# A change to a kernel

A Trainium2 kernel in Tile. Each change is traced through the code before it is run; then its result is given, and at the end why.

## The inputs

From the reference program:

~~~python
D_MODEL = 2048
BATCH = 1
SEQ = 512
DEPTH = 2
D_MIX = D_MODEL
HEAD_DIM = 128
N_HEADS_A = 8
N_HEADS_B = 8
D_A = N_HEADS_A * HEAD_DIM
D_B = N_HEADS_B * HEAD_DIM
IDX_HEADS = 16
IDX_DIM = 64
TOPK_MAX = 256
Q_BLOCK = 128
RET_CHUNK = 128
N_BUCKETS = 32
MAX_EXACT = 16
MAX_DISTANCE = 128
ROPE_BASE = 10000.0
EPS = 1e-6
IN_SIZES = (D_A, HEAD_DIM, HEAD_DIM, D_A, IDX_HEADS * IDX_DIM, IDX_DIM, IDX_HEADS, D_B, D_B, D_B, D_B)
N_IN = 2 * D_A + 2 * HEAD_DIM + IDX_HEADS * IDX_DIM + IDX_DIM + IDX_HEADS + 4 * D_B
kernel_name = "hymba_dsa_retnet_hybrid"
_drawn_inputs = setup_inputs
def setup_inputs(seed: int = 0) -> dict:
    key = jax.random.key(seed)
    ks = jax.random.split(key, 12)
    f32 = jnp.float32
    x = jax.random.normal(ks[0], (BATCH, SEQ, D_MODEL), f32)
    c = jax.random.normal(ks[1], (BATCH, D_MODEL), f32)
    positions = jnp.broadcast_to(jnp.arange(SEQ, dtype=jnp.int32)[None, :], (BATCH, SEQ))
    rel_bias = 0.5 * jax.random.normal(ks[2], (N_BUCKETS, N_HEADS_A), f32)
    norm_gain = 1.0 + 0.05 * jax.random.normal(ks[3], (DEPTH, D_MODEL), f32)
    w_mod = 0.5 * D_MODEL ** -0.5 * jax.random.normal(ks[4], (DEPTH, D_MODEL, 3 * D_MODEL), f32)
    b_mod = 0.02 * jax.random.normal(ks[5], (DEPTH, 3 * D_MODEL), f32)
    w_in = D_MODEL ** -0.5 * jax.random.normal(ks[6], (DEPTH, D_MODEL, N_IN), f32)
    q_norm_gain = 1.0 + 0.05 * jax.random.normal(ks[7], (DEPTH, HEAD_DIM), f32)
    k_norm_gain = 1.0 + 0.05 * jax.random.normal(ks[8], (DEPTH, HEAD_DIM), f32)
    ret_norm_gain = 1.0 + 0.05 * jax.random.normal(ks[9], (DEPTH, D_B), f32)
    w_out = D_MIX ** -0.5 * jax.random.normal(ks[10], (DEPTH, D_MIX, D_MODEL), f32)
    return {"x": x, "c": c, "positions": positions, "rel_bias": rel_bias,
            "norm_gain": norm_gain, "w_mod": w_mod, "b_mod": b_mod, "w_in": w_in,
            "q_norm_gain": q_norm_gain, "k_norm_gain": k_norm_gain,
            "ret_norm_gain": ret_norm_gain, "w_out": w_out}
def setup_inputs(seed=0):
    import zlib
    import numpy as np
    out = dict(_drawn_inputs(seed))
    spreads = {}
    factors = {'rel_bias': 3.762,
     'norm_gain': 2.748,
     'b_mod': 2.718,
     'q_norm_gain': 8.0,
     'k_norm_gain': 8.0,
     'ret_norm_gain': 5.435}
    for name, (base, spread) in spreads.items():
        noise = np.random.default_rng([zlib.crc32(name.encode()), seed]).standard_normal(out[name].shape)
        drawn = base * np.exp(spread * noise) if base else spread * noise
        out[name] = __import__('jax').numpy.asarray(drawn.astype(out[name].dtype))
    for name, factor in factors.items():
        out[name] = (out[name] * factor).astype(out[name].dtype)
    return out
~~~

## The kernel

This version passes the check below. Parts that the changes do not touch are left out, as marked.

~~~python
import math
from collections import deque
from contextlib import ExitStack
import numpy as np
import concourse.bass as bass
import concourse.tile as tile
from concourse import mybir
from concourse._compat import with_exitstack
F32 = mybir.dt.float32
F32R = mybir.dt.float32r
BF = mybir.dt.bfloat16
I32 = mybir.dt.int32
AF = mybir.ActivationFunctionType
OP = mybir.AluOpType
PSUM = bass.MemoryType.PSUM
DRAM = bass.MemoryType.DRAM
AX = mybir.AxisListType
P = 128
T = 512
NB = T // P
D = 2048
KT = D // P
DEPTH = 2
HA = 8
HB = 8
N_IN = 7504
QA, KA, VA, GA, QI, KI, WI, QB, KB, VB, GB = (
    0, 1024, 1152, 1280, 2304, 3328, 3392, 3408, 4432, 5456, 6480)
EPS = 1e-6
NEG = -1e30
REPL = -3e38
TOPK = 128
QT0 = TOPK
GBUFS = 28
BUD = 4.0
MWBUFS = 2
MODN = [{"QA": 0.5, "GA": 1.0, "GB": 1.5, "OUT": 1.65}, {"QA": 1.0, "GA": 1.0}]
DEBUG = False
PLAN = [("S", 0, 0), ("E", 4, 0, 2, 2, 0, 0), ("E", 5, 0, 2, 2, 0, 0), ("S", 0, 1), ("E", 4, 0, 2, 2, 0, 1), ("E", 5, 0, 2, 2, 0, 1),
# ... lines 40 to 46 left out
NE = 8
EARLY = [max(it[3] for it in PLAN if it[0] == "E" and it[1] == i) for i in range(NE)]
RMOD = 4.0
RBIAS, KBIAS = 7.0, 7
REST = [(0, 2, k) for k in range(16)] + [(1, q, k) for k in range(16) for q in (0, 1)] + [(1, 2, k) for k in range(16)]
HVA = 0
M0AHEAD = 4
MX0 = 2
KS = ((0, 1, 2, 3, 8, 9, 12, 13), (4, 5, 6, 7, 10, 11, 14, 15))
WA = 24
AT = {7: [("head", 0, 4), ("head", 4, 8), ("warm", 48)]}
AT_H = 8
AFTER = (0, 2, 1)
WB = 60
WK = 4
NEU = 0
EG = (1, 2, 3, 4, 5, 6, 12, 13)
SUMS = (7, 15)
LOADS = [("x", 0, 8), ("m", 0, 2), ("x", 8, 16), ("m", 0, 4), ("c", 0, 1), ("m", 0, 8), ("c", 1, 3)]
RATE = 390.0
T0, M1 = 28.8, 23.0
CLOCKS = {"SP": 27.0, "ACT": T0 + 1.2, "DVE": T0 + 1.5, "PE": T0}
WB0 = 4
WB1 = 16
WB2 = 14
C_ID, C_C, C_CAUS, C_INV, C_THR, C_BLK, C_ONE, C_END = 0, 128, 144, 272, 273, 274, 278, 406
C_BM, C_NG, C_RG, C_QG, C_KG, C_RB, C_RS, C_TOP, C_ALL = 406, 502, 534, 550, 552, 554, 562, 570, 571
def shape_constants():
# ... lines 75 to 78 left out
    half = 64
# ... lines 80 to 84 left out
    cst[:, C_THR] = np.tile((np.array(thr, np.float64) - 0.5).astype(np.float32), 4)
# ... lines 86 to 95 left out
def laid_out(host):
    cst, dec = shape_constants()
    prm = np.zeros((P, C_ALL - C_END), np.float32)
    def put(c0, rows):
        prm[:, c0 - C_END:c0 - C_END + rows.shape[0]] = rows.T
# ... lines 101 to 107 left out
    put(C_RB, np.tile(rel, (4, 1)).T)
    put(C_RS, np.tile(np.concatenate([np.zeros_like(rel[:1]), rel[:31]]), (4, 1)).T)
    put(C_TOP, np.tile(rel[31], 16)[None])
    seq = [(0, q, k) for k in range(KT) for q in (0, 1)] + REST
# ... lines 112 to 117 left out
class Group:
    def __init__(self, W, cols, kper, kind, nt, act, evac, pool="pj", pre=None, post=None, name="", kr=(0, KT), t0=0):
        self.t0 = t0
        self.W, self.cols, self.kper, self.kind, self.nt = W, cols, kper, kind, nt
        self.act, self.evac, self.pool, self.pre, self.post, self.name = act, evac, pool, pre, post, name
        self.N = sum(w for _, w in cols)
        self.k0, self.k1 = kr
        self.nch = (self.k1 - self.k0) // kper
        self.ps = None
class Product:
    def __init__(self, W, parts, form, act, done, pre=None, name="PROD"):
        self.W, self.parts, self.form, self.act = W, parts, form, act
        self.done, self.pre, self.name = done, pre, name
        self.post, self.nch = None, 2
@with_exitstack
def hybrid_trunk(ctx, tc, xt, positions, wmod, w_in, w_out, w_out1, cst_d, dec_d, out):
    nc = tc.nc
    arena = ctx.enter_context(tc.tile_pool(name="arena", bufs=1))
    ring = ctx.enter_context(tc.tile_pool(name="ring", bufs=3))
    gen = ctx.enter_context(tc.tile_pool(name="gen", bufs=GBUFS))
    small = ctx.enter_context(tc.tile_pool(name="small", bufs=1))
    psum = ctx.enter_context(tc.tile_pool(name="psum", bufs=4, space=PSUM))
    dram = ctx.enter_context(tc.tile_pool(name="dram", bufs=1, space=DRAM))
    ctx.enter_context(tc.manual_schedule(engines={mybir.EngineType.Pool}))
    mm = nc.tensor.matmul
    act = nc.scalar.activation
    stt = nc.vector.scalar_tensor_tensor
    tt = nc.vector.tensor_tensor
    ts = nc.vector.tensor_scalar
    dma = nc.sync.dma_start
    adma = nc.scalar.dma_start
    def G(name, dt=F32):
        return gen.tile([P, T], dt, name=name, tag="g")
    def MW(dt=F32):
        return gen.tile([P, D], dt, name="mw", tag="mw", bufs=MWBUFS)
    def PX(name):
        return psum.tile([P, T], F32, name=name, tag="px")
    def A(i, name, dt=F32):
        return arena.tile([P, T], dt, name=name, tag=f"A{i}")
    def sm(name, n, tag=None, bufs=1, dt=F32):
        return small.tile([P, n], dt, name=name, tag=tag or name, bufs=bufs)
    def f(a):
        return a.bitcast(F32)
    def transposed(o, i, idn):
        nc.tensor.transpose(o, i, idn)
    cst = sm("cst", C_ALL)
    posi = gen.tile([P, T], I32, name="posi", tag="g")
# ... lines 165 to 167 left out
    ident = cst[:, C_ID:C_ID + P]
    caus = cst[:, C_CAUS:C_CAUS + P]
    ones = cst[:, C_ONE:C_ONE + P]
    eps = sm("eps", 1)
# ... lines 172 to 175 left out
    xs_d = [xt.rearrange("(k p) t -> k p t", p=P), dram.tile([KT, P, T], F32, name="xs1")]
    bias_d = dram.tile([NB, P, HA, T], F32, name="bias_d")
# ... lines 178 to 180 left out
    def bm(l, o, n):
        return cst[:, C_BM + 3 * KT * l + o:C_BM + 3 * KT * l + o + n]
    def ng(l, o, n):
        return cst[:, C_NG + KT * l + o:C_NG + KT * l + o + n]
    MD = [sm(f"md{l}", 3 * KT) for l in range(DEPTH)]
    MB = [sm(f"mb{l}", 3 * KT) for l in range(DEPTH)]
    for l in range(DEPTH):
# ... lines 188 to 190 left out
        nc.vector.tensor_copy(MB[l][:, 2 * KT:], bm(l, 2 * KT, KT))
    def mod_col(l, q, k):
        n = 2 * k + q if q < 2 else 2 * KT + k
        return MD[l][:, n:n + 1]
    tasks = deque()
    flags = set()
    def spawn(g):
        tasks.append(g)
    def fill(budget):
        spent = 0.0
        for g in list(tasks):
            if spent >= budget:
                break
            while True:
                r = next(g, None)
                if r is None:
                    tasks.remove(g)
                    break
                cost, again = r
                spent += cost
                if not again or spent >= budget:
                    break
    def need(flag):
        n = 0
        while flag not in flags:
            n += 1
            assert n < 10000 and tasks, flag
            fill(1e9)
        if n:
            print("drained for", flag, n)
    stream = []
    wf, whl = {}, {}
    st = {"dma": 0, "hi": 0, "split": 0, "i": 0, "mod": 0.0}
    form = {}
    def block(g, ch, part):
        s, c0 = part
        return g.W[c0 // 256, 2 * s + ch].rearrange("p (k n) -> p k n", n=256)
    def load_product(i):
        g, ch = stream[i]
        parts = list(g.parts)
        if g.form == "plain":
            wf[i] = ring.tile([P, 1024], F32, name="wf", tag="wf")
# ... lines 233 to 246 left out
    def load_chunk(i):
        g, ch = stream[i]
        if isinstance(g, Product):
            return load_product(i)
        t = G("wf") if i in EG else ring.tile([P, 1024], F32, name="wf", tag="wf")
        v = t[:, :g.kper * g.N].rearrange("p (k n) -> p k n", n=g.N)
        o = 0
        for c0, w in g.cols:
            src = g.W[(g.k0 + ch * g.kper) * P:(g.k0 + (ch + 1) * g.kper) * P, c0:c0 + w]
            dma(v[:, :, o:o + w], src.rearrange("(k p) n -> p k n", p=P))
            o += w
        wf[i] = t
    extra = {}
    def split_hi(i):
        g, ch = stream[i]
        for t, c in extra.pop(i, ()):
            tt(wf[i][:, c], wf[i][:, c], t, op=OP.add)
        n, slot = (1024, i % 4) if isinstance(g, Product) else (g.kper * g.N, 0)
        h = form["x"][:, :1024] if slot == 3 else G("wh", F32R) if i in EG else ring.tile([P, 1024], F32R, name="wh", tag="wh")
        act(h[:, :n], wf[i][:, :n], AF.Copy)
        whl[i] = h
    def split_lo(i):
        g, ch = stream[i]
        n, slot = (1024, i % 4) if isinstance(g, Product) else (g.kper * g.N, 0)
        lo = form["x"][:, 1024:] if slot == 3 else G("wl", F32R) if i in EG else ring.tile([P, 1024], F32R, name="wl", tag="wl")
        tt(lo[:, :n], wf.pop(i)[:, :n], f(whl[i][:, :n]), op=OP.subtract)
        whl[i] = (whl[i], lo)
    def ahead(nd, ns, nh=0):
        while st["dma"] < min(nd, len(stream)):
            load_chunk(st["dma"])
            st["dma"] += 1
        while st["hi"] < min(max(ns, nh), len(stream)):
            split_hi(st["hi"])
            st["hi"] += 1
            if st["split"] < ns:
                split_lo(st["split"])
                st["split"] += 1
        while st["split"] < min(ns, len(stream)):
            split_lo(st["split"])
            st["split"] += 1
    def step(budget=3.0, modn=2):
        i = st["i"]
        st["i"] += 1
        g, ch = stream[i]
        first, last = ch == 0, ch == g.nch - 1
        ahead(i + 5 + isinstance(g, Product), i + 3 + isinstance(g, Product))
        if g.pre:
            g.pre(ch)
        st["mod"] += modn
        state["gate"] = f(whl[max(whl)][1][:, :1])
        while st["mod"] >= 1.0:
            st["mod"] -= 1.0
            next(modgen, None)
        if not last:
            fill(budget)
        chunk_mm(i)
        if g.post:
            g.post(ch)
        if last:
            fill(budget)
            if DEBUG:
                print(i, g.name, [t.__name__ for t in tasks])
    def product_mm(i):
        g, ch = stream[i]
        wh, wl = whl.pop(i)
        if ch == 0:
            g.ps = [psum.tile([P, T], F32, name=f"pj{n}", tag=t) for n, t in enumerate(("pj", "px"))]
        for n in range(2):
            q = g.ps[n][:, :256]
            for kk in range(4):
                ah, al = g.act(4 * ch + kk)
                o = 256 * kk + n * P
                s0, s1 = ch == 0 and kk == 0, ch == 1 and kk == 3
                mm(q, wh[:, o:o + P], ah, start=s0, stop=False)
                mm(q, wl[:, o:o + P], ah, start=False, stop=False)
                mm(q, wh[:, o:o + P], al, start=False, stop=s1)
        if ch == 1:
            g.done([q[:, :256] for q in g.ps])
    def chunk_mm(i, only=None, late=None):
        g, ch = stream[i]
        if isinstance(g, Product):
            return product_mm(i)
        if g.ps is None:
            g.ps = [psum.tile([P, T], F32, name=f"pj{n}", tag=g.pool) for n in range(g.nt)]
        end = only is None or only == g.kper - 1
        last = end and ch == g.nch - 1
        wh, wl = whl.pop(i) if end else whl[i]
        def low(n, k, o, s1):
            ah, al = g.act(k)
            if g.kind == "t":
                mm(g.ps[n][:, g.t0:], wh[:, o + n * P:o + (n + 1) * P], al[:, g.t0:], start=False, stop=s1)
            else:
                mm(g.ps[n][:, :g.N], al[:, n * P:(n + 1) * P], wh[:, o:o + g.N], start=False, stop=s1)
        def high(n, k, o, s0):
            ah, al = g.act(k)
            if g.kind == "t":
                q, o = g.ps[n][:, g.t0:], o + n * P
                mm(q, wh[:, o:o + P], ah[:, g.t0:], start=s0, stop=False)
                mm(q, wl[:, o:o + P], ah[:, g.t0:], start=False, stop=False)
            else:
                q = g.ps[n][:, :g.N]
                mm(q, ah[:, n * P:(n + 1) * P], wh[:, o:o + g.N], start=s0, stop=False)
                mm(q, ah[:, n * P:(n + 1) * P], wl[:, o:o + g.N], start=False, stop=False)
        ks = [(g.k0 + ch * g.kper + kk, kk * g.N) for kk in (range(g.kper) if only is None else (only,))]
        if only is not None:
            for n in range(g.nt):
                high(n, *ks[0], ks[0][0] == g.k0)
        for n in range(g.nt):
            for k, o in ks:
                if only is None:
                    high(n, k, o, k == g.k0)
                low(n, k, o, k == g.k1 - 1)
            if last:
                if late is None:
                    g.evac(n, g.ps[n])
                else:
                    late.append((g.evac, n, g.ps[n]))
        if last:
            g.ps = None
    def mod_add(l, q, k, w, lo=0, hi=D):
        init = mpart["t"] if lo else 0.0
        a = mod_col(l, q, k)
        if hi < D:
            a = mpart["t"] = sm("mp", 1, bufs=4)
        if "gate" in state:
            nc.gpsimd.tensor_copy(a, state["gate"])
        nc.vector.tensor_tensor_reduce(w[:, lo:hi], w[:, lo:hi], cb[:, lo:hi], scale=ng(l, k, 1) if q == 1 else 1.0,
                                       scalar=init, op0=OP.mult, op1=OP.add, accum_out=a)
    def mod_end(l, a, n):
        tt(MD[l][:, a:a + n], MD[l][:, a:a + n], MB[l][:, a:a + n], op=OP.add)
# ... lines 377 to 380 left out
    def mod0_loads(lim=None):
        while m0["load"] < len(steps0):
# ... lines 383 to 387 left out
            if lo == 0:
# ... lines 389 to 396 left out
                else:
                    m0_tile[b] = arena.tile([P, D], F32, name="mw0", tag=f"HP{k[1]}")
# ... lines 399 to 401 left out
    def mod0_add():
        n = m0["add"]
        mod0_loads(n + 1)
        b, lo, hi = steps0[n]
        mod_add(0, b % 2, b // 2, m0_tile[b], lo, hi)
        end = b % 2 == 1 and hi == D
        if end:
            mod_end(0, b - 1, 2)
        m0["add"] += 1
        return b // 2, end
    def mod_rest():
        tiles = {}
        def load(j, lo):
            if j < len(REST):
                if lo == 0:
                    tiles[j] = MW()
                dma(tiles[j][:, lo:lo + D // 2], wmod[2 * KT + j][:, lo:lo + D // 2])
# ... lines 419 to 430 left out
    Hh, Hl = {}, {}
    HP = {}
    def HLT(k, name):
        if k % 2 == 0:
            HP[k // 2] = arena.tile([P, 4 * T], F32R, name=name, tag=f"HP{k // 2}")
        o = 2 * T * (k % 2)
        t = HP[k // 2][:, o:o + 2 * T]
        return t[:, :T], t[:, T:]
    def make_h(l, k, xt, rstd):
        u = G("u")
        hh, hl = HLT(k, "h")
        for c, r in zip(HALF, rstd) if isinstance(rstd, list) else [(slice(0, T), rstd)]:
            stt(u[:, c], xt[:, c], mod_col(l, 1, k), r, op0=OP.mult, op1=OP.mult)
            act(hh[:, c], u[:, c], AF.Identity, bias=mod_col(l, 0, k))
        for c in HALF if isinstance(rstd, list) else [slice(0, T)]:
            stt(hl[:, c], u[:, c], mod_col(l, 0, k), f(hh[:, c]), op0=OP.add, op1=OP.subtract)
        Hh[k], Hl[k] = hh, hl
    def put_y(k, yt, n=T):
        hh, hl = HLT(k, "y")
        act(hh[:, :n], yt[:, :n], AF.Copy)
        tt(hl[:, :n], yt[:, :n], f(hh[:, :n]), op=OP.subtract)
        Hh[k], Hl[k] = hh, hl
    def hact(k):
        return Hh[k], Hl[k]
    def add_sq(ssq, xt, k):
        if k == 0:
            act(ssq, xt, AF.Square)
        else:
            q = G("sq")
            act(q, xt, AF.Square)
            tt(ssq, ssq, q, op=OP.add)
    wz = sm("wz", P, dt=BF)
    nc.vector.memset(wz, 0.0)
    def warm(n, on=None, ps=None):
        if n:
            ps = PX("pw") if ps is None else ps
            if on is not None:
                mm(ps[:, P:P + 1], ones, on, start=True, stop=True)
            for _ in range(n):
                mm(ps[:, :P], wz, wz, start=True, stop=True)
    HALF = (slice(0, T // 2), slice(T // 2, T))
    def rstd_col(pss, n, tag="px", fill=0):
        r = sm("rcol", NB)
        nc.vector.tensor_reduce(r, pss[:, :n].rearrange("p (k j) -> p j k", j=NB), axis=AX.X, op=OP.add)
        act(r, r, AF.Sqrt, bias=eps, scale=1.0 / D)
        nc.vector.reciprocal(r, r)
        if fill:
            fill()
        state["prb"] = []
        for c in HALF:
            pb = psum.tile([P, T], F32, name="prb", tag=tag)[:, c]
            for j in range(2):
                n = c.start // P + j
                mm(pb[:, j * P:(j + 1) * P], r[:, n:n + 1].to_broadcast([P, P]), ident, start=True, stop=True)
            state["prb"].append(pb)
    def copy_rstd():
        state["rstd"] = G("rstd")
        for c, pb in zip(HALF, state.pop("prb")):
            act(state["rstd"][:, c], pb, AF.Copy)
    X = {}
    state = {}
    def load_x(k):
        X[k] = A(k, "xT")
        dma(X[k], xs_d[0][k])
    def row_sums(ps, q, col):
        for j in range(NB):
            mm(ps[:, col + j:col + j + 1], q[:, j * P:(j + 1) * P], ones[:, :1], start=True, stop=True)
        return col + NB
    def bcast_c(i):
        ps = PX("pc")
        for j in range(4):
            n = 4 * i + j
            mm(ps[:, j * P:(j + 1) * P], cs[:, n:n + 1].to_broadcast([P, P]), ident, start=True, stop=True)
        return ps
    def make_xr(k):
        if "prb" in state:
            for c, pb in zip(HALF, state["prb"]):
                tt(X[k][:, c], X[k][:, c], pb, op=OP.mult)
        else:
            tt(X[k], X[k], state["rstd"], op=OP.mult)
    def make_hh(k):
        hh, hl = HLT(k, "h")
        act(hh, X[k], AF.Identity, bias=mod_col(0, 0, k), scale=mod_col(0, 1, k))
        Hh[k], Hl[k] = hh, hl
    def make_hv(k):
        act(X[k], X[k], AF.Identity, bias=mod_col(0, 0, k), scale=mod_col(0, 1, k))
    def make_hl(k):
        tt(Hl[k], X[k], f(Hh[k]), op=OP.subtract)
    def start():
        rot, bias = rot_tables(), bias_tables()
# ... lines 521 to 529 left out
        pss = psum.tile([P, T], F32, name="prs", tag="pj")
        warm(WA, ps=pss[:, P:])
# ... lines 532 to 536 left out
        warm(WB, ps=pss[:, P:])
        def cbs(i):
            v = cb[:, i * T:(i + 1) * T]
            if i % 2:
                nc.vector.tensor_copy(v, pc[i])
            else:
                act(v, pc[i], AF.Copy)
        pk = psum.tile([P, T], F32, name="pk", tag="pj")
        def head(lo, hi):
            for k in range(lo, hi):
                mm(pk[:, :2 * P], cs[:, k:k + 1].to_broadcast([P, P]), m0_tile[k // 8][:, k % 8 * 2 * P:(k % 8 + 1) * 2 * P],
                   start=k == 0, stop=k == KT - 1)
# ... lines 549 to 568 left out
        rstd_col(pss, col, tag="pj", fill=lambda: head(AT_H, KT))
# ... lines 570 to 572 left out
        warm(WK, ps=pss[:, P:])
# ... lines 574 to 587 left out
        return rot, bias
    def early_groups(rot, bias):
        ops, free = [], dict(CLOCKS)
        def op(eng, dur, urg, emit, deps=(), lat=0.12):
            o = {"e": eng, "d": dur, "u": urg, "f": emit, "p": [d for d in deps if d], "l": lat, "end": None}
            ops.append(o)
            return o
        def at(t):
            return {"end": t, "l": 0.0}
        first_k, first_c = {}, {}
        for n, (i, only, ks, _) in enumerate(WORK):
# ... lines 599 to 601 left out
        ms, hh, hl = {}, {}, {}
# ... lines 603 to 683 left out
        for ev, n, ps in final:
            ev(n, ps)
        pos_tables()
        act(onesr, ones, AF.Copy)
        flags.add("pos")
        next(bias)
        for l in range(DEPTH):
            ts(gqk[l], cst[:, C_QG + l:C_QG + l + 1], cst[:, C_KG + l:C_KG + l + 1], P ** -0.5, op0=OP.mult, op1=OP.mult)
        X.clear()
        st.update(i=NS, dma=NS, hi=NS, split=NS)
        while stores:
            stores.popleft()()
        spawn(rot)
        spawn(bias)
    groups = []
    def pre_l1(ch):
        if ch == 0:
            warm(WB2)
            make_h(1, 0, X[0], state["prb"])
            make_h(1, 1, X[1], state["prb"])
            copy_rstd()
        if ch < 7:
            for k in (2 * ch + 2, 2 * ch + 3):
                make_h(1, k, X[k], state["rstd"])
        if ch == 7:
            X.clear()
    tab = {}
    stores = deque()
    def rot_tables():
        pos = tab["pos"]
        ang, n, r = G("ang"), G("nn"), G("rr")
        ts(ang, pos, cst[:, C_INV:C_INV + 1], None, op0=OP.mult)
        magic = 12582912.0
        ts(n, ang, 1.0 / (2 * math.pi), magic, op0=OP.mult, op1=OP.add)
        ts(n, n, magic, None, op0=OP.subtract)
        c1 = 6.28125
        c2 = float(np.float32(2 * math.pi - c1))
# ... lines 721 to 735 left out
        tt(r, r, n, op=OP.add)
# ... lines 737 to 768 left out
    UNITS = [(j, q) for j in reversed(range(NB)) for q in range(8)]
    def indicators(j, q, dve=False, room=None):
        w = P * (j + 1)
        ind = []
        for i in range(2):
            t = room[:, 2 * T * i:2 * T * i + 2 * T] if room is not None else gen.tile([P, 2 * T], BF, name="ind", tag="g")
# ... lines 775 to 783 left out
    def unit_mm(j, q, ind, dve=False):
        w = P * (j + 1)
        ps = PX("pb")
        for i in range(3):
            for tau in (3, 2, 1, 0):
                mm(ps[32 * tau:32 * tau + 32, :w], tab["parts"][dve][i], ind[tau],
                   start=i == 0, stop=i == 2, tile_position=(0, 32 * tau))
        return j, q, ps
    def unit_end(j, q, ps):
        w = P * (j + 1)
        bt = G("bt")
        act(bt[:, :w], ps[:, :w], AF.Identity, bias=tab["top"])
        def store():
            dma(bias_d[j].rearrange("(q r) h s -> q (r h) s", q=8)[q][:, :w], bt[:, :w])
        stores.append(store)
    def bias_tables():
        yield 0.0, False
        left = UNITS[NEU:]
        while left:
            pair, left = left[:2 - len(left) % 2], left[2 - len(left) % 2:]
            room = gen.tile([P, 2 * D], BF, name="mw", tag="mw", bufs=MWBUFS)
# ... lines 805 to 816 left out
    def layer(l):
        W_in, W_out = w_in[l], (w_out, w_out1)[l]
        first = l == 0
        L = {}
        def evac_s(j, ps):
            if j == 0:
                L["VH"], L["VL"] = G("vah", F32R), G("val", F32R)
# ... lines 824 to 868 left out
        SAB = {}
        def evac_qi(base):
            def ev(n, ps):
                nt = base + n
                sa = A(2 * nt, "sa", F32R)
                sb = A(2 * nt + 1, "sb", F32R)
                c = slice(QT0, T)
                act(sa[0:64, c], ps[0:64, c], AF.Copy)
                act(sb[64:128, c], ps[64:128, c], AF.Copy)
                tt(sa[64:128, c], ps[0:64, c], f(sa[0:64, c]), op=OP.subtract)
                tt(sb[0:64, c], ps[64:128, c], f(sb[64:128, c]), op=OP.subtract)
                SAB[nt] = (sa, sb)
                spawn(idx_task(nt))
            return ev
        done_idx = []
        def idx_task(nt):
            while ("ki", l) not in flags:
                yield 0.0, False
# ... lines 887 to 906 left out
        def topk_task():
            L["mask"] = {0: caus}
            for j in range(1, NB):
                w = P * (j + 1)
                a = L["acc"][j]
                m8 = sm("m8", 8, bufs=2)
                for r in range(TOPK // 8):
                    nc.vector.max(m8, a[:, :w])
                    nc.vector.match_replace(a[:, :w], m8, a[:, :w], REPL)
                    yield 2 * (w + 66) / 960, True
                ts(a[:, :w], a[:, :w], -2e38, NEG, op0=OP.is_ge, op1=OP.mult)
                L["mask"][j] = a
            flags.add(("mask", l))
            yield 0.3, False
        vc = {}
        def evac_vb(half):
            def ev(j, ps):
                m = sm("vm", 4, bufs=2)
                v4 = ps.rearrange("p (h e) -> p h e", e=P)
                nc.vector.tensor_reduce(m, v4, axis=AX.X, op=OP.add)
                ts(m, m, 1.0 / P, None, op0=OP.mult)
                t = G("vc")
                tt(t.rearrange("p (h e) -> p h e", e=P), v4,
                   m.unsqueeze(2).to_broadcast([P, 4, P]), op=OP.subtract)
                vc[half, j] = t
            return ev
        def evac_qk(g):
            got = {}
            def ev(n, ps):
                if n == 0 and first:
                    need("rot")
                if n == 0 and g == 0:
                    need(("idx", l))
                b = A(2 * n, "rb_")
                t = A(8 + 2 * g + n, "ra_") if 2 * g + n < 8 else G("ra_")
                act(b[0:64], ps[64:128], AF.Copy)
                act(b[64:128], ps[0:64], AF.Copy)
                tt(t, ps, tab["cos"], op=OP.mult)
                got[n] = (b, t)
                if n == 3:
                    spawn(rot_task(g, got))
            return ev
        def rot_task(g, got):
            hl = {}
            for n in (0, 2, 1, 3):
# ... lines 952 to 959 left out
                if n == 2:
                    spawn(ret_task(2 * g, hl[0], hl[2]))
                if n == 3:
                    spawn(ret_task(2 * g + 1, hl[1], hl[3]))
                yield 1.8, n in (0, 1)
        def ret_task(h, q, k):
            (qh, ql), (kh, kl) = q, k
            while h > 0 and ("sc", l, h - 1) not in flags:
                yield 0.0, False
            dk, dk2 = G("dec"), G("dec2")
            dma(dk, dec_d[h][:, :T])
            dma(dk2, dec_d[h][:, T:])
            vh, vl = G("vh", F32R), G("vl", F32R)
            o = (h % 4) * P
            for j in range(NB):
                v = vc[h // 4, j][:, o:o + P]
                act(vh[:, j * P:(j + 1) * P], v, AF.Copy)
                tt(vl[:, j * P:(j + 1) * P], v, f(vh[:, j * P:(j + 1) * P]), op=OP.subtract)
            yield 0.8, True
            S = {}
            def scores(ps, o, j, c0):
                n = T - c0
                kb = slice(j * P, (j + 1) * P)
                dst = ps[:, o:o + n]
                mm(dst, kh[:, kb], qh[:, c0:], start=True, stop=False)
                mm(dst, kh[:, kb], ql[:, c0:], start=False, stop=False)
                mm(dst, kl[:, kb], qh[:, c0:], start=False, stop=True)
            def split(ps, d, width):
                s, sh, sl = G("s"), G("sh", F32R), G("sl", F32R)
                tt(s[:, :width], ps[:, :width], d[:, :width], op=OP.mult)
                act(sh[:, :width], s[:, :width], AF.Copy)
                tt(sl[:, :width], s[:, :width], f(sh[:, :width]), op=OP.subtract)
                return sh, sl
            ps = PX("psc")
            scores(ps, 0, 0, 0)
            a = split(ps, dk, T)
# ... lines 996 to 1036 left out
        Y = {}
        def evac_qa(g):
            got = {}
            def ev(j, ps):
                if j == 0:
                    need(("sc", l, HB - 1))
                    got["ss"] = sm("ssq4", 4 * NB, bufs=2)
                q = got[j] = G("qtok")
                act(q, ps, AF.Copy)
                scr = G("qsq")
                for n in range(4):
                    act(scr[:, :P], ps[:, n * P:(n + 1) * P], AF.Square,
                        accum_out=got["ss"][:, 4 * j + n:4 * j + n + 1])
                if j == NB - 1:
                    spawn(rq_task(g, got))
# ... lines 1052 to 1089 left out
            def logits(ps, o, j):
                w = max(P * (j + 1), 256)
                qb = slice(j * P, (j + 1) * P)
                dst = ps[:, o:o + w]
                mm(dst, qh[:, qb], L["KH"][:, :w], start=True, stop=False)
                mm(dst, qh[:, qb], L["KL"][:, :w], start=False, stop=False)
                mm(dst, ql[:, qb], L["KH"][:, :w], start=False, stop=True)
            def soft(j, ps, o):
                t, bo = bt[j]
                w = P * (j + 1)
                v = t[:, bo:bo + w]
                mx, su = sm("mx", 1, bufs=6), sm("su", 1, bufs=6)
                tt(v, ps[:, o:o + w], v, op=OP.add)
                nc.vector.tensor_tensor_reduce(v, v, L["mask"][j][:, :w], scale=1.0, scalar=-3e38,
                                               op0=OP.add, op1=OP.max, accum_out=mx)
                ts(mx, mx, -1.0, None, op0=OP.mult)
                act(v, v, AF.Exp, bias=mx, accum_out=su)
                nc.vector.reciprocal(su, su)
                Lt[j] = (v, su)
# ... lines 1109 to 1129 left out
        def value_task(h):
            V = [prob.pop(h), prob.pop(h + 1)]
            PT = {}
            def turned(*parts):
                ps = PX("ptr")
                hi, lo = G("pth", F32R), G("ptl", F32R)
                o = 0
                for k, qs in parts:
                    PT[k, qs[0] // 2] = (hi, lo, o, qs)
                    for j in qs:
                        for v in V:
                            transposed(ps[:, o:o + P], v[j][0][:, k * P:(k + 1) * P], ident)
                            o += P
                act(hi, ps, AF.Copy)
                tt(lo, ps, f(hi), op=OP.subtract)
            def values(half):
                ps = PX("patt")
                keys = [k for k in range(NB) if (k, half) in PT]
# ... lines 1148 to 1172 left out
        def evac_g(base):
            def ev(n, ps):
                k = base + n
                need(("att", l, k) if k < 8 else ("ret", l, k - 8))
                s = G("silu")
                act(s, ps, AF.Silu)
                tt(Y[k], Y[k], s, op=OP.mult)
            return ev
        def post_last(ch):
            for k in (2 * ch, 2 * ch + 1) if ch < 6 else (12, 13, 14, 15) if ch == 7 else ():
                if first:
                    put_y(k, Y.pop(k))
                else:
                    put_y(k, Y[k], 256 if k in KS[0] else T)
            if not first and ch >= 2:
                for m in (1, 3, 2):
                    form_t(m, ch - 2)
        Q = 256
        TF = {}
# ... lines 1192 to 1213 left out
        def strassen(g):
# ... lines 1215 to 1217 left out
            def plain(s, c):
                return lambda k: (Hh[KS[s][k]][:, c], Hl[KS[s][k]][:, c])
            def tform(m):
                return lambda k: TF[m, k]
            def xin(ch):
                if ch == 0:
                    for n in range(4):
                        t = r[n] = A(KS[0][4 * (g % 2) + n], "xr") if g else G("xr")
                        dma(t, xs_d[l][4 * g + n])
                    if g == 0:
                        L["ng"] = sm("ng", KT)
                        ts(L["ng"], MD[l][:, 2 * KT:], -1.0, None, op0=OP.mult)
            def gate(n, c, v, q):
                stt(r[n][:, c], v, q[:, 4 * g + n:4 * g + n + 1], r[n][:, c], op0=OP.mult, op1=OP.add)
            pos = MD[l][:, 2 * KT:]
            put = dma if g == 3 else nc.gpsimd.dma_start
            def d1(q):
                for i in range(2):
                    a = r["a", i] = G("pa")[:, :Q]
                    act(a, q[i], AF.Copy)
                    gate(i, lo, q[i], pos)
            def d2(q):
                for i in range(2):
                    gate(i, lo, q[i], pos)
            def d5(q):
                r["q5"] = q
            def d6(q):
                for i in range(2):
                    a = r["a", i]
                    tt(a, a, q[i], op=OP.subtract)
                    c = r["c", i] = G("pc")[:, :Q]
                    tt(c, r["q5"][i], a, op=OP.add)
            def d7(q):
                for i in range(2):
                    gate(2 + i, lo, q[i], L["ng"])
                    gate(2 + i, hi, q[i], L["ng"])
            def d3(q):
                for i in range(2):
                    gate(i, hi, q[i], pos)
                    put(out[(4 * g + i) * P:(4 * g + i + 1) * P, :], r[i])
            def d4(q):
                for i in range(2):
                    gate(2 + i, hi, r["c", i], L["ng"])
                    gate(2 + i, lo, r["a", i], L["ng"])
                    gate(i, hi, r["c", i], pos)
                    gate(2 + i, lo, q[i], L["ng"])
                    put(out[(4 * g + 2 + i) * P:(4 * g + 3 + i) * P, :], r[2 + i])
            at = {0: [(1, 6), (1, 7)], 1: [(3, 6), (3, 7)], 2: [(2, 6), (2, 7)],
                  4: [(4, 0)], 5: [(4, 1), (4, 2)], 6: [(4, 3)], 7: [(4, 4), (4, 5)], 8: [(4, 6)], 9: [(4, 7)]}
            def pre(n):
                def p(ch):
                    if n == 0:
                        xin(ch)
                    if g == 0:
                        for v in at.get(2 * n + ch, ()):
                            form_t(*v)
                return p
            seq = [([(0, N1)], "plain", plain(0, lo), d1),
# ... lines 1276 to 1280 left out
                   ([(1, N1)], "more", plain(1, hi), d3)]
            return [Product(W_out, *v, pre=pre(n)) for n, v in enumerate(seq)]
        xr = {}
        ss = {}
        def pre_out(g):
            def pre(ch):
                if ch == 0:
                    for n in range(4):
                        t = G("xr")
                        dma(t, xs_d[l][4 * g + n])
                        xr[4 * g + n] = t
            return pre
        def evac_out(g):
            def ev(n, ps):
                k = 4 * g + n
                t = A(k, "xn") if first else G("xo")
                stt(t, ps, mod_col(l, 2, k), xr.pop(k), op0=OP.mult, op1=OP.add)
                if first:
                    X[k] = t
                    if k == 0:
                        ss["t"] = G("ssq")
                    if k < KT - 2:
                        add_sq(ss["t"], t, k)
                        if k == KT - 5:
                            act(sm("dummy", 1), ss["t"][:, :1], AF.Sqrt)
                    else:
                        q = G("sq")
                        act(q, t, AF.Square)
                        if k == KT - 2:
                            ss["q"] = q
                        else:
                            pss = PX("prs")
                            row_sums(pss, ss.pop("t"), 0)
                            row_sums(pss, ss.pop("q"), NB)
                            warm(WB0)
                            row_sums(pss, q, 2 * NB)
                            warm(WB1, q[:, :1])
                            rstd_col(pss, 3 * NB)
                    dma(xs_d[1][k], t)
                else:
                    dma(out[k * P:(k + 1) * P, :], t)
            return ev
        gs = []
        S = Group(W_in, [(KA, 256), (KI, 80)], 2, "tok", 4, hact, evac_s, pre=None if first else pre_l1, name="S")
        part = {}
        def keep(key, t0):
            def ev(n, ps):
                t = G("part")
                act(t[:, t0:], ps[:, t0:], AF.Copy)
                part[key, n] = t
            return ev
        def joined(keys, evac, base=0, t0=0):
            def ev(n, ps):
                t = G("join")
                tt(t[:, t0:], ps[:, t0:], part.pop(keys[n])[:, t0:], op=OP.add)
                evac(base + n, t)
            return ev
        if first:
            def more(key, t0):
                def ev(n, ps):
                    t = part[key, n][:, t0:]
                    tt(t, ps[:, t0:], t, op=OP.add)
                return ev
            made = {}
            for it in PLAN:
# ... lines 1346 to 1351 left out
                else:
                    _, e, a, b, kper, ch = it[:6]
                    only = it[6] if len(it) > 6 else None
                    if (e, a, b) not in made:
                        cols = [(QI + 256 * e, 256)] if e < 4 else [(QB + P * (e - 4), P), (KB + P * (e - 4), P)]
                        t0 = QT0 if e < 4 else 0
                        made[e, a, b] = Group(W_in, cols, kper, "t", 2, hact, (more if a else keep)(e, t0), pool="px", name="B",
                                              kr=(a, b), t0=t0)
                    g = made[e, a, b]
                    if (e, a, b, ch) not in made:
                        made[e, a, b, ch] = len(gs)
                        gs.append((g, ch))
                    i = made[e, a, b, ch]
                g, ch = gs[i]
                k0 = g.k0 + ch * g.kper
                ks = range(k0, k0 + g.kper) if only is None else [k0 + only]
                WORK.append((i, only, ks, len(ks) * (1.85 if g is S else 1.05 if g.t0 else 1.36)))
            seq = [Group(W_in, [(QI + 512 * i, 512)], 2, "t", 4, hact,
                         joined([(2 * i, 0), (2 * i, 1), (2 * i + 1, 0), (2 * i + 1, 1)], evac_qi(4 * i), t0=QT0),
                         name="Q3", kr=(EARLY[2 * i], KT), t0=QT0) for i in range(2)]
        else:
            seq = [S] + [Group(W_in, [(QI + 512 * g, 512)], 2, "t", 4, hact, evac_qi(4 * g), name="QI", t0=QT0)
                         for g in range(2)]
        seq += [Group(W_in, [(VB + 512 * g, 512)], 2, "tok", 4, hact, evac_vb(g), name="VB") for g in range(2)]
        for g in range(4):
            cols = [(QB + 256 * g, 256), (KB + 256 * g, 256)]
            if first and 4 + 2 * g < NE:
                keys = [(4 + 2 * g, 0), (5 + 2 * g, 0), (4 + 2 * g, 1), (5 + 2 * g, 1)]
                seq.append(Group(W_in, cols, 2, "t", 4, hact, joined(keys, evac_qk(g)), name="QK",
                                 kr=(EARLY[4 + 2 * g], KT)))
            else:
                seq.append(Group(W_in, cols, 2, "t", 4, hact, evac_qk(g), name="QK"))
        seq += [Group(W_in, [(QA + 512 * g, 512)], 2, "tok", 4, hact, evac_qa(g), name="QA") for g in range(2)]
        seq += [Group(W_in, [(GA + 512 * g, 512)], 2, "t", 4, hact, evac_g(4 * g), name="GA") for g in range(2)]
        seq += [Group(W_in, [(GB + 512 * g, 512)], 2, "t", 4, hact, evac_g(8 + 4 * g),
                      post=post_last if g == 1 else None, name="GB") for g in range(2)]
        if first:
            seq += [Group(W_out, [(512 * g, 512)], 2, "t", 4, hact, evac_out(g), pre=pre_out(g), name="OUT")
                    for g in range(4)]
        else:
            seq += [p for g in range(4) for p in strassen(g)]
        for g in seq:
            gs += [(g, ch) for ch in range(g.nch)]
        return gs
    n0 = None
    WORK = []
    SLACK = {"DVE": 0.25, "ACT": 0.2, "SP": 0.3}
    for l in range(DEPTH):
        gs = layer(l)
        stream.extend(gs)
        if l == 0:
            n0, NS = len(gs), max(w[0] for w in WORK) + 1
    S0 = stream[0][0]
    with tc.manual_schedule():
        early_groups(*start())
# ... lines 1407 to 1411 left out
_INS = ["x", "c", "positions", "rel_bias", "norm_gain", "w_mod", "b_mod", "w_in",
        "q_norm_gain", "k_norm_gain", "ret_norm_gain", "w_out"]
def kernel(**inputs):
# ... lines 1415 to 1418 left out
    for name, a in laid_out({n: np.ascontiguousarray(inputs[n]) for n in _INS}).items():
        arrays[f"in_{name}_dram"] = a
        args.append(nc.dram_tensor(f"in_{name}_dram", a.shape, mybir.dt.from_np(a.dtype),
                                   kind="ExternalInput").ap())
    args.append(nc.dram_tensor("out_0_dram", (D, T), F32, kind="ExternalOutput").ap())
# ... lines 1424 to 1428 left out
~~~

## The check

Each version is built for the chip and then run in the instruction-level simulator with its race detector on. The run must end, and the outputs must be finite and agree with the reference within bounds. A version can fail by a data race, a semaphore race, a deadlock, NaN or inf, wrong values, a read of memory that it has not written, or a refusal by the build. The simulator fills memory that was never written with NaN and refuses most reads of bytes that still belong to an earlier tile. Tile gives a tile its slot at its first write; tiles of one tag take their slots in the order in which the code first writes them, while other ready work may be reordered; a deadlock over slots is found when the kernel is built.

## Change 1, to the kernel above

~~~diff
--- before.py
+++ after.py
@@ -289,7 +289,14 @@
         st["i"] += 1
         g, ch = stream[i]
         first, last = ch == 0, ch == g.nch - 1
-        ahead(i + 5 + isinstance(g, Product), i + 3 + isinstance(g, Product))
+        if g.name == "EDGE" and last:
+            edge(i)
+            ahead(i + 5, i + 3)
+            return
+        if not (g.name == "VB0" and ch == 1):
+            ahead(i + 5 + isinstance(g, Product), i + 3 + isinstance(g, Product))
+        if g.name == "EDGE":
+            return
         if g.pre:
             g.pre(ch)
         st["mod"] += modn
@@ -299,7 +306,12 @@
             next(modgen, None)
         if not last:
             fill(budget)
-        chunk_mm(i)
+        if g.name == "VB0" and ch < 2:
+            token_half(i, ch)
+            if ch:
+                ahead(i + 5, i + 3)
+        else:
+            chunk_mm(i)
         if g.post:
             g.post(ch)
         if last:
@@ -322,6 +334,43 @@
                 mm(q, wh[:, o:o + P], al, start=False, stop=s1)
         if ch == 1:
             g.done([q[:, :256] for q in g.ps])
+    def edge(i):
+        g, _ = stream[i]
+        w = [whl.pop(i - 1), whl.pop(i)]
+        for half, c in enumerate(HALF):
+            for pr in range(2):
+                ps = PX("pe")
+                for m in range(2):
+                    q = ps[:, 2 * P * m:2 * P * m + 2 * P]
+                    for k in range(g.k0, g.k1):
+                        ah, al = g.act(k)
+                        wh, wl = w[(k - g.k0) // 2]
+                        o = T * (k % 2) + (2 * pr + m) * P
+                        mm(q, wh[:, o:o + P], ah[:, c], start=k == g.k0, stop=False)
+                        mm(q, wl[:, o:o + P], ah[:, c], start=False, stop=False)
+                        mm(q, wh[:, o:o + P], al[:, c], start=False, stop=k == g.k1 - 1)
+                g.evac(half, pr, ps)
+            g.post(half)
+    def token_half(i, ch):
+        g, _ = stream[i]
+        if ch == 0:
+            g.ps = [psum.tile([P, T], F32, name=f"pj{n}", tag=g.pool) for n in range(g.nt)]
+        for half in range(1 + ch):
+            if half:
+                g.half()
+            for x in (i - 1, i)[half == 0 and ch:] if ch else (i,):
+                wh, wl = whl[x]
+                for n in (2 * half, 2 * half + 1):
+                    q = g.ps[n]
+                    for kk in range(2):
+                        k, o = 2 * (x - i + ch) + kk, kk * T
+                        ah, al = g.act(k)
+                        a, b = ah[:, n * P:(n + 1) * P], al[:, n * P:(n + 1) * P]
+                        mm(q, a, wh[:, o:o + T], start=k == 0, stop=False)
+                        mm(q, a, wl[:, o:o + T], start=False, stop=False)
+                        mm(q, b, wh[:, o:o + T], start=False, stop=False)
+        if ch:
+            whl.pop(i - 1), whl.pop(i)
     def chunk_mm(i, only=None, late=None):
         g, ch = stream[i]
         if isinstance(g, Product):
@@ -445,6 +494,15 @@
         for c in HALF if isinstance(rstd, list) else [slice(0, T)]:
             stt(hl[:, c], u[:, c], mod_col(l, 0, k), f(hh[:, c]), op0=OP.add, op1=OP.subtract)
         Hh[k], Hl[k] = hh, hl
+    def make_h2(k, half, r):
+        c = HALF[half]
+        u = G("u")[:, :2 * P]
+        if half == 0:
+            Hh[k], Hl[k] = HLT(k, "h")
+        hh, hl = Hh[k][:, c], Hl[k][:, c]
+        stt(u, X[k][:, c], mod_col(1, 1, k), r, op0=OP.mult, op1=OP.mult)
+        act(hh, u, AF.Identity, bias=mod_col(1, 0, k))
+        stt(hl, u, mod_col(1, 0, k), f(hh), op0=OP.add, op1=OP.subtract)
     def put_y(k, yt, n=T):
         hh, hl = HLT(k, "y")
         act(hh[:, :n], yt[:, :n], AF.Copy)
@@ -696,13 +754,32 @@
         spawn(rot)
         spawn(bias)
     groups = []
+    def norm_half(half, ssq, qs):
+        pss = psum.tile([P, T], F32, name="prs", tag="pj")
+        for n, q in enumerate([ssq[:, HALF[half]]] + qs):
+            for j in range(2):
+                mm(pss[:, 2 * n + j:2 * n + j + 1], q[:, j * P:(j + 1) * P], ones[:, :1], start=True, stop=True)
+        r = sm("rcol2", 2, bufs=2)
+        nc.vector.tensor_reduce(r, pss[:, :10].rearrange("p (k j) -> p j k", j=2), axis=AX.X, op=OP.add)
+        act(r, r, AF.Sqrt, bias=eps, scale=1.0 / D)
+        nc.vector.reciprocal(r, r)
+        pb = psum.tile([P, T], F32, name="prb", tag="pj")[:, :2 * P]
+        for j in range(2):
+            mm(pb[:, j * P:(j + 1) * P], r[:, j:j + 1].to_broadcast([P, P]), ident, start=True, stop=True)
+        if half == 0:
+            state["rstd"] = G("rstd")
+        state["half"] = pb
+    def copy_half(half):
+        act(state["rstd"][:, HALF[half]], state.pop("half"), AF.Copy)
+    def second_half():
+        pb = state["half"]
+        make_h2(0, 1, pb)
+        make_h2(1, 1, pb)
+        copy_half(1)
+        for k in (2, 3):
+            make_h2(k, 1, state["rstd"][:, HALF[1]])
     def pre_l1(ch):
-        if ch == 0:
-            warm(WB2)
-            make_h(1, 0, X[0], state["prb"])
-            make_h(1, 1, X[1], state["prb"])
-            copy_rstd()
-        if ch < 7:
+        if 0 < ch < 7:
             for k in (2 * ch + 2, 2 * ch + 3):
                 make_h(1, k, X[k], state["rstd"])
         if ch == 7:
@@ -921,13 +998,13 @@
         vc = {}
         def evac_vb(half):
             def ev(j, ps):
-                m = sm("vm", 4, bufs=2)
-                v4 = ps.rearrange("p (h e) -> p h e", e=P)
-                nc.vector.tensor_reduce(m, v4, axis=AX.X, op=OP.add)
-                ts(m, m, 1.0 / P, None, op0=OP.mult)
+                if (half, j) == (0, 0):
+                    vc["m"] = sm("vm", HB * NB, bufs=1)
+                m = vc["m"][:, (NB * half + j) * 4:(NB * half + j) * 4 + 4]
                 t = G("vc")
-                tt(t.rearrange("p (h e) -> p h e", e=P), v4,
-                   m.unsqueeze(2).to_broadcast([P, 4, P]), op=OP.subtract)
+                for n in range(4):
+                    act(t[:, n * P:(n + 1) * P], ps[:, n * P:(n + 1) * P], AF.Identity, accum_out=m[:, n:n + 1])
+                ts(m, m, -1.0 / P, None, op0=OP.mult)
                 vc[half, j] = t
             return ev
         def evac_qk(g):
@@ -973,8 +1050,9 @@
             o = (h % 4) * P
             for j in range(NB):
                 v = vc[h // 4, j][:, o:o + P]
-                act(vh[:, j * P:(j + 1) * P], v, AF.Copy)
-                tt(vl[:, j * P:(j + 1) * P], v, f(vh[:, j * P:(j + 1) * P]), op=OP.subtract)
+                m = vc["m"][:, (NB * (h // 4) + j) * 4 + h % 4:(NB * (h // 4) + j) * 4 + h % 4 + 1]
+                act(vh[:, j * P:(j + 1) * P], v, AF.Identity, bias=m)
+                stt(vl[:, j * P:(j + 1) * P], v, m, f(vh[:, j * P:(j + 1) * P]), op0=OP.add, op1=OP.subtract)
             yield 0.8, True
             S = {}
             def scores(ps, o, j, c0):
@@ -1293,35 +1371,42 @@
         def evac_out(g):
             def ev(n, ps):
                 k = 4 * g + n
-                t = A(k, "xn") if first else G("xo")
+                if g == 3:
+                    stt(xr[k], ps, mod_col(l, 2, k), xr[k], op0=OP.mult, op1=OP.add)
+                    return
+                t = X[k] = A(k, "xn")
                 stt(t, ps, mod_col(l, 2, k), xr.pop(k), op0=OP.mult, op1=OP.add)
-                if first:
-                    X[k] = t
-                    if k == 0:
-                        ss["t"] = G("ssq")
-                    if k < KT - 2:
-                        add_sq(ss["t"], t, k)
-                        if k == KT - 5:
-                            act(sm("dummy", 1), ss["t"][:, :1], AF.Sqrt)
-                    else:
-                        q = G("sq")
-                        act(q, t, AF.Square)
-                        if k == KT - 2:
-                            ss["q"] = q
-                        else:
-                            pss = PX("prs")
-                            row_sums(pss, ss.pop("t"), 0)
-                            row_sums(pss, ss.pop("q"), NB)
-                            warm(WB0)
-                            row_sums(pss, q, 2 * NB)
-                            warm(WB1, q[:, :1])
-                            rstd_col(pss, 3 * NB)
-                    dma(xs_d[1][k], t)
-                else:
-                    dma(out[k * P:(k + 1) * P, :], t)
+                if k == 0:
+                    ss["t"] = G("ssq")
+                add_sq(ss["t"], t, k)
+                if k == KT - 5:
+                    act(sm("dummy", 1), ss["t"][:, :1], AF.Sqrt)
+                dma(xs_d[1][k], t)
             return ev
+        def edge_out(half, pr, ps):
+            for m in range(2):
+                k = 12 + 2 * pr + m
+                if half == 0:
+                    X[k] = A(k, "xn")
+                t = X[k][:, HALF[half]]
+                stt(t, ps[:, 2 * P * m:2 * P * m + 2 * P], mod_col(l, 2, k), xr[k][:, HALF[half]], op0=OP.mult, op1=OP.add)
+                q = G("sq")[:, :2 * P]
+                act(q, t, AF.Square)
+                ss.setdefault(half, []).append(q)
+        def edge_post(half):
+            norm_half(half, ss["t"], ss.pop(half))
+            if half == 0:
+                for k in (0, 1):
+                    make_h2(k, 0, state["half"])
+                copy_half(0)
+            else:
+                for k in (2, 3):
+                    make_h2(k, 0, state["rstd"][:, HALF[0]])
+                for k in range(12, KT):
+                    dma(xs_d[1][k], X[k])
+                    xr.pop(k)
         gs = []
-        S = Group(W_in, [(KA, 256), (KI, 80)], 2, "tok", 4, hact, evac_s, pre=None if first else pre_l1, name="S")
+        S = Group(W_in, [(KA, 256), (KI, 80)], 2, "tok", 4, hact, evac_s, name="S")
         part = {}
         def keep(key, t0):
             def ev(n, ps):
@@ -1372,7 +1457,12 @@
         else:
             seq = [S] + [Group(W_in, [(QI + 512 * g, 512)], 2, "t", 4, hact, evac_qi(4 * g), name="QI", t0=QT0)
                          for g in range(2)]
-        seq += [Group(W_in, [(VB + 512 * g, 512)], 2, "tok", 4, hact, evac_vb(g), name="VB") for g in range(2)]
+        vb = [Group(W_in, [(VB + 512 * g, 512)], 2, "tok", 4, hact, evac_vb(g), name="VB") for g in range(2)]
+        if first:
+            seq += vb
+        else:
+            vb[0].name, vb[0].pre, vb[0].half = "VB0", pre_l1, second_half
+            seq = [vb[0]] + seq + [vb[1]]
         for g in range(4):
             cols = [(QB + 256 * g, 256), (KB + 256 * g, 256)]
             if first and 4 + 2 * g < NE:
@@ -1386,8 +1476,9 @@
         seq += [Group(W_in, [(GB + 512 * g, 512)], 2, "t", 4, hact, evac_g(8 + 4 * g),
                       post=post_last if g == 1 else None, name="GB") for g in range(2)]
         if first:
-            seq += [Group(W_out, [(512 * g, 512)], 2, "t", 4, hact, evac_out(g), pre=pre_out(g), name="OUT")
-                    for g in range(4)]
+            seq += [Group(W_out, [(512 * g, 512)], 2, "t", 4, hact, evac_out(g), pre=pre_out(g), name="OUT",
+                          kr=(0, 12 if g == 3 else KT)) for g in range(4)]
+            seq += [Group(W_out, [(1536, 512)], 2, "t", 4, hact, edge_out, post=edge_post, name="EDGE", kr=(12, KT))]
         else:
             seq += [p for g in range(4) for p in strassen(g)]
         for g in seq:
~~~

### Trace

1. Hunks in order.
 - `step`: an EDGE last chunk calls `edge`; other EDGE steps only load ahead; VB0 ch 0 and 1 go to `token_half`, with `ahead` moved after it for ch 1.
 - `edge`: px banks, `whl` of two chunks, k 12..15, by token halves.
 - `token_half`: four pj banks, k 0..3.
 - `make_h2`: half of the HP tiles and u, reads X and an rstd.
 - `norm_half`, `copy_half`, `second_half`: pj banks, `rcol2`, one rstd tile written by halves, `state["half"]`.
 - `pre_l1`: ch 0 work removed.
 - `evac_vb`, `ret_task`: centring moved partly to ScalarE, and means kept in `vm` [128, 32].
 - `evac_out`, `edge_out`, `edge_post`: group 3 accumulates k 0..11 into xr, then EDGE finishes it.
 - Groups: S loses its pre; VB0 comes first in layer 1; OUT 3 has kr (0,12), EDGE has kr (12,16).

2. Does holding two weight chunks overrun the three wh slots? At EDGE ch 0 (index e), `ahead(e+5, e+3)` has splits e, e+1, e+2, which is three. At e+1, `edge` pops e and e+1 before `ahead(e+6, e+4)` writes e+3 into the slot of e. wf: loading e+4 takes the slot of e+1, already split. For VB0 at v: splits v, v+1, v+2; at v+1 the leading `ahead` is skipped, `token_half` reads v and v+1, then the later `ahead` writes v+3. The slots suffice.

3. `edge` indices: k=12 gives w[0], o = 0 + (2pr+m)*128; k=13 gives o from 512; k=15 gives w[1], o up to 512+384+128 = 1024. Each q is 256 fp32 wide, two groups in one bank, the second starting after the first is closed. The start flag of m=1 clears bits, not the finished data of m=0. Sums are right. `edge_out` reads q m at columns 256m and xr[k] half, with k = 12..15, all written by `evac_out` for g == 3.

4. `token_half` by hand. ch 0: half 0, x = v, n = 0, 1, k = 0, 1; start at k=0. ch 1: half 0 slices `[1:]`, x = v+1, k = 2, 3. half 1 slices `[False:]`, x = v then v+1, k = 0..3, n = 2, 3. Each n gets every k once. ch 2..7 go through `chunk_mm` with g.ps kept; `k == g.k1 - 1` stops at 15. Each n has its own bank. This closes.

5. pj slots: `norm_half(0)` takes prs, prb; `norm_half(1)` takes prs, prb; then pj0, pj1 at ch 0 take the first two, whose readers (`tensor_reduce`, make_h2 0 and 1, `copy_half(0)`) all come earlier. pj2, pj3 are first written at ch 1 half 1, after `g.half()` has issued the readers of the second prb. No cycle over these slots shows in the printed lines.

6. HP overwrite: does `make_h2(0, 0, ...)` destroy y that the remaining product needs? It rewrites HP0 during EDGE; EDGE half 1 reads only k 12..15, i.e. HP6 and HP7. OUT 3 on k 0..11 is issued earlier, and `make_h2(2, 0)` takes HP1. Tile tracks the reuse. `make_h2` for half 1 does not call HLT again, so it writes the same tile. Legal: VectorE has one PSUM tensor input, r.

7. Modulation: EDGE steps return before `next(modgen, None)`. Printed rates give 8+16+24 and 30*1.65 = 49.5, so 97.5 calls. Loads are by halves, so 48 tiles suggest 96 calls. `mod_rest` and the caller of `step` are partly left out, so the exact offset is unseen; the printed figures still cover it.

8. rstd halves: who writes columns 256..511 of `state["rstd"]` before their first read? `norm_half` with half 0 does `state["rstd"] = G("rstd")`, a tile with no contents. `edge_post(0)` calls `copy_half(0)`, writing HALF[0] = 0..255. `edge_post(1)` calls `make_h2(k, 0, state["rstd"][:, HALF[0]])`, reading only 0..255. `norm_half(1)` writes `state["half"]`, not rstd. The only remaining writer is `copy_half(1)` inside `second_half`.

9. When does `second_half` run? It is `vb[0].half`, called in `token_half` under `if half:`, with `for half in range(1 + ch)`. At ch 0 the range is {0}, so no call. At ch 1 it runs, inside `token_half(i, 1)`, after half 0.

10. What reads rstd before that? `step` calls `if g.pre: g.pre(ch)` ahead of `token_half`. VB0 has `pre = pre_l1`. At ch 0, `0 < ch < 7` is false. At ch 1 it is true: k in (4, 5), `make_h(1, k, X[k], state["rstd"])`. rstd is no list, so `[(slice(0, T), rstd)]` gives `stt(u[:, 0:512], xt[:, 0:512], mod_col, rstd, ...)`: all 512 columns of rstd are read, 256..511 included.

11. Could reordering save it? The later write in `copy_half(1)` is a write after this read in program order, so Tile would hold the write behind the read, never the read behind the write. In the previous code `copy_rstd` wrote both halves at ch 0 before any use. Here columns 256..511 of the rstd slot are untouched since the slot was given. The slot is one of 28 under tag "g", cycled through many times in layer 0, so those bytes still belong to an earlier tile; were the slot fresh they would be NaN. Either is a read of unwritten bytes.

12. Remaining places. `pre_l1` ch 2..6 makes k 6..15 after the full write, each before its use in ch 3..7. `evac_vb`: ScalarE Identity with `accum_out` into vm columns up to (4*1+3)*4+4 = 32, then scaled by -1/128; `ret_task` adds m as bias, and h=7, j=3 reads column 31. Correct. The vc tiles now live through S and QI, four more "g" slots; `s_task` and `idx_task` lines are left out, so the slot total cannot be formed. xs_d[1] rows 12..15 are stored after both halves of X are written. `pss[:, :10]` covers five sources of two columns: ssq and four squares. Nothing else fails in sight.

13. Weighing: the only fault established is the read in step 10, met on every schedule, at VB0 ch 1 before `second_half`. A slot deadlock at build through the longer-lived vc tiles, or a shortage of modulation calls, is possible only through unseen lines. The forecast is a refused read of the rstd tile's second half.

Verdict before the run: it reads memory that it has not written, or goes out of bounds (chance of passing: 6 in 100).

### Result

The version read memory that it had not written, or went out of bounds.

~~~text
RuntimeError: Attempt to read data for sbuf tensor rstd_8972 (id: 1325) accessed memory that's potentially conflicting with
  - sq_7983 (line 150, id: 1181)
~~~

## Trying a fix

Step 10 found this fault. The refused tensor `rstd_8972` (id 1325) is the tile of `G("rstd")`; its columns 256..511 still belong to `sq_7983` (id 1181), to which "line 150" refers. The repair must place the `make_h` of k = 4, 5 after `copy_half(1)`, before ch 2.

~~~diff
--- before.py
+++ after.py
@@ -779,6 +779,8 @@
         for k in (2, 3):
             make_h2(k, 1, state["rstd"][:, HALF[1]])
+        for k in (4, 5):
+            make_h(1, k, X[k], state["rstd"])
     def pre_l1(ch):
-        if 0 < ch < 7:
+        if 1 < ch < 7:
             for k in (2 * ch + 2, 2 * ch + 3):
                 make_h(1, k, X[k], state["rstd"])
~~~

Both halves of `rstd` are now written before its first full-width read. HP2 is filled within ch 1 and first used at ch 2, and no tile is added, only the order of two `u` tiles moves. The failing version already got past the build, so a slot deadlock is unlikely. The main risk is a hidden second fault: the modulation calls before layer 1 come to 97.5 against 96, with `mod_rest` partly left out. Chance of passing: 80 in 100.

The patched version passed the check.

The run confirms the cure under the check, though the patched version was not run on a chip. The message does not name the columns; that they are 256..511 follows from steps 8 to 10. Both token halves stay split; given up is making h for k = 4, 5 ahead of half 0's matmuls. "The repair must place the `make_h` of k = 4, 5 after `copy_half(1)`" is too strict: `make_h2` could make half 0 earlier and half 1 there. The modulation worry rested on left-out lines.

## Why change 1 failed

The rule is that a write placed later in the code cannot feed an earlier read: Tile orders the write behind it. This follows from program order and from the stated check. Before the change, `copy_rstd()` filled both halves at ch 0, ahead of every full-width reader. By the code a chip would be harmed: tokens 256..511 of h for k = 4 and 5 would be scaled by leftover data. Not run on a chip.

The trace in hindsight. The forecast before the run was right. Steps 8 to 10 decided it, with step 11 excluding rescue by reordering. The `o` ranges, chunk indices and the `vm` width of 32 recount as stated, as does the modulation sum 97.5.

Step 11 placed the bytes with an earlier tile of tag "g"; the message bears this out and names an `sq`. Step 7's 96 calls and "the printed figures still cover it" rest on left-out lines of `mod_rest` and on the unprinted caller. Step 12's doubt over the "g" slots held by `vc` rests on left-out lines too. The failing version built and ran, and the patched version, which keeps both changes, passed, so neither doubt was a fault under this check.

To carry over. When a tile that was written whole is now written in halves at different points, list every reader and check that each one stands after the writes of all the columns that it reads, for a full-width reader the writes of both halves, including readers in a `pre` hook that runs before the step's own body.
